# A change to a kernel

A Trainium2 kernel in raw Bass. Each change is traced through the code before it is run; then its result is given, and at the end why.

## The inputs

From the reference program:

~~~python
D_MODEL = 1024
BATCH = 1
SEQ = 256
DEPTH = 1
DEC_BATCH = 8
DEC_SEQ = 1
PAST_LEN = 2048
PAGE_SIZE = 128
CONV_CH = 384
CONV_WIDTH = 31
DIL_GROUPS = ((128, 1), (512, 4), (2048, 16))
DIL_HPG = 4
DIL_HEAD_DIM = 32
DIL_HEADS = 12
DIL_WIDTH = 384
MOBA_HEADS = 4
MOBA_HEAD_DIM = 64
MOBA_WIDTH = 256
MOBA_BLOCK = 256
MOBA_TOP_K = 3
MOBA_Q_CHUNK = 32
FF_HIDDEN = 4 * D_MODEL
N_BRANCH = 3
REL_BUCKETS = 32
REL_MAX_EXACT = 16
REL_MAX_DIST = 2048
N_ATT_HEADS = DIL_HEADS + MOBA_HEADS
NORM_EPS = 1e-6
IN_COLS = 2 * CONV_CH + 3 * DIL_WIDTH + 3 * MOBA_WIDTH + N_BRANCH * D_MODEL
kernel_name = 'gated_parallel_conv_dilated_moba_decoder_step'
F32 = jnp.float32
~~~

The reference program's inputs, by name, type and shape:

~~~text
x_prompt: float32 [1, 256, 1024]
x_sample: float32 [8, 1, 1024]
state_conv: float32 [1, 8, 30, 384]
state_dil_k0: float32 [1, 8, 128, 4, 32]
state_dil_v0: float32 [1, 8, 128, 4, 32]
state_dil_k1: float32 [1, 8, 512, 4, 32]
state_dil_v1: float32 [1, 8, 512, 4, 32]
state_dil_k2: float32 [1, 8, 2048, 4, 32]
state_dil_v2: float32 [1, 8, 2048, 4, 32]
cache_k: float32 [1, 160, 128, 4, 64]
cache_v: float32 [1, 160, 128, 4, 64]
page_table: int32 [8, 16]
rel_bias: float32 [32, 16]
norm_mix_g: float32 [1, 1024]
w_in: float32 [1, 1024, 5760]
b_gate: float32 [1, 3072]
conv_w: float32 [1, 31, 384]
conv_b: float32 [1, 384]
conv_ln_g: float32 [1, 384]
conv_ln_b: float32 [1, 384]
w_conv_out: float32 [1, 384, 1024]
dil_qn_g: float32 [1, 32]
dil_kn_g: float32 [1, 32]
w_dil_out: float32 [1, 128, 1024]
moba_qn_g: float32 [1, 64]
moba_kn_g: float32 [1, 64]
w_moba_out: float32 [1, 256, 1024]
w_out: float32 [1, 1024, 1024]
norm_ffn_g: float32 [1, 1024]
w_ff1: float32 [1, 1024, 4096]
w_ff2: float32 [1, 4096, 1024]
~~~

## The kernel

This version passes the check below. Parts that the changes do not touch are left out, as marked.

~~~python
from contextlib import ExitStack
import concourse.bass as bass
import numpy as np
from concourse import mybir
F32 = mybir.dt.float32
F32R = mybir.dt.float32r
I32 = mybir.dt.int32
U32 = mybir.dt.uint32
ALU = mybir.AluOpType
ACT = mybir.ActivationFunctionType
AX = mybir.AxisListType
P = 128
D = 1024
KD = D // P
SEQ, NS = 256, 8
T = SEQ + NS
C, KC, TAPS = 384, 3, 31
HALO = TAPS - 1
GROUPS = ((128, 1), (512, 4), (2048, 16))
NG, HPG, DH = 3, 4, 32
# ... lines 21 to 29 left out
TW = SEQ + P - 1
# ... lines 31 to 53 left out
POFF, _n = {}, 0
for _k, _w in (("g_mix", KD), ("g_ffn", KD), ("b_gate", 3 * KD), ("conv_w", KC * TAPS), ("conv_b", KC),
               ("ln_g", KC), ("ln_b", KC), ("dqn", 1), ("dkn", 1), ("mqn", 1), ("mkn", 1)):
    POFF[_k] = (_n, _n + _w)
    _n += _w
NPARAM = _n
# ... lines 60 to 64 left out
def shape_constants():
    c = np.zeros((P, NCONST), np.float32)
    p = np.arange(P)
    def put(name, a):
        lo, hi = OFF[name]
        c[:a.shape[0], lo:hi] = a.reshape(a.shape[0], hi - lo)
# ... lines 71 to 105 left out
def build_layer(nc, A, O):
    base = -(-nc.sbuf_base // 32) * 32
    room = nc.sbuf_usable_end - base
    scratch = nc.dram_tensor("bias_rows", [16, TW], F32).ap()
    with ExitStack() as ctx:
# ... lines 111 to 120 left out
        def sem(name):
            return ctx.enter_context(nc.semaphore(name))
        xT = sb("xT", [P, KD, T])
        const = sb("const", [P, NCONST])
        param = sb("param", [P, NPARAM])
        squ = sb("squ", [P, 2, T])
        rx = sb("rx", [P, T])
# ... lines 128 to 141 left out
        uext = sb("uext", [P, KC, HALO + SEQ])
        usx = sb("usx", [P, KC, NS, TAPS])
        ca = sb("ca", [P, KC, T])
        cb = sb("cb", [P, KC, T])
        csq = sb("csq", [P, KC, T], at=uext_at)
# ... lines 147 to 169 left out
        bias = sb("bias", [P, 92])
# ... lines 171 to 217 left out
        ps = ctx.enter_context(nc.psum_tensor("ps", [P, 8, 512], F32))
        def cst(name, rows=P):
            return const[0:rows, OFF[name][0]:OFF[name][1]]
        def par(name, k=0):
            return param[:, POFF[name][0] + k:POFF[name][0] + k + 1]
        ident, ones = cst("ident"), cst("ones")
        ps_s1 = ps[:, 4:6, :].rearrange("p a b -> p (a b)")
        first_in, const_in, page_in, hot_in, small_in, state_in = (sem(n) for n in (
            "first_in", "const_in", "page_in", "hot_in", "small_in", "state_in"))
        unit_in = [sem(f"unit_in{u}") for u in range(3)]
        x_in = [sem(f"x_in{t}") for t in range(3)]
        w_in = [sem(f"w_in{s}") for s in range(3)]
        wo_in = [sem(f"wo_in{s}") for s in range(2)]
        kv_in = [sem(f"kv_in{s}") for s in range(3)]
        e_in = [sem(f"e_in{s}") for s in range(2)]
        fw_in = [sem(f"fw_in{s}") for s in range(4)]
        rows_out, sv_in = sem("rows_out"), sem("sv_in")
        tab_clear, tab_in = sem("tab_clear"), sem("tab_in")
        stored, conv_stored, copied, y_stored = sem("stored"), sem("conv_stored"), sem("copied"), sem("y_stored")
        x_squared, x_std, x_scaled, h_turned, h_ready = (sem(n) for n in (
            "x_squared", "x_std", "x_scaled", "h_turned", "h_ready"))
        x_turned, x_out_dve, x_out_act = sem("x_turned"), sem("x_out_dve"), sem("x_out_act")
        rows_made, bias_made, bias_copied = sem("rows_made"), sem("bias_made"), sem("bias_copied")
        idx_ready = sem("idx_ready")
        whi_ready, wlo_ready, hin_hi, m_hi = sem("whi_ready"), sem("wlo_ready"), sem("hin_hi"), sem("m_hi")
        m_sum, inv_ready = sem("m_sum"), sem("inv_ready")
        z_done, z_evac = sem("z_done"), sem("z_evac")
        sq_ready, ms_done, std_done, qn_done = sem("sq_ready"), sem("ms_done"), sem("std_done"), sem("qn_done")
        rstd_done, expanded = sem("rstd_done"), sem("expanded")
# ... lines 247 to 253 stand in the diff
        route_ready, route_dot, sel_ready, sel_turned, selT_ready, sel_spread, sel_read = (sem(n) for n in (
            "route_ready", "route_dot", "sel_ready", "sel_turned", "selT_ready", "sel_spread", "sel_read"))
        mc_ready, mc_turned, dg_ready, max_spread, sub_ready, exp_done, sum_ready, den_dot, den_read = (
            sem(n) for n in ("mc_ready", "mc_turned", "dg_ready", "max_spread", "sub_ready", "exp_done",
                             "sum_ready", "den_dot", "den_read"))
        pvd_done, pvm_done, so_ready = sem("pvd_done"), sem("pvm_done"), sem("so_ready")
        vo_ready, vt_done, vd_copied = sem("vo_ready"), sem("vt_done"), sem("vd_copied")
        mean_done, xc_ready, csq_ready, var_done, cstd, cy_ready, cyn, csg, cact_ready = (sem(n) for n in (
            "mean_done", "xc_ready", "csq_ready", "var_done", "cstd", "cy_ready", "cyn", "csg", "cact_ready"))
        score_done, l_ready, p_exp, p_ready, pt_done, pt_evac, o_done, o_evac = (sem(n) for n in (
            "score_done", "l_ready", "p_exp", "p_ready", "pt_done", "pt_evac", "o_done", "o_evac"))
        gate_ready, br_done, br_read, m_ready = sem("gate_ready"), sem("br_done"), sem("br_read"), sem("m_ready")
        wo_done, x1_ready, x1_squared, x1_added, x1_summed, x1_std = (sem(n) for n in (
            "wo_done", "x1_ready", "x1_squared", "x1_added", "x1_summed", "x1_std"))
        h_hi, h_lo = sem("h_hi"), sem("h_lo")
        hi_ready, lo_ready, ff_done, bank_free = (sem(n) for n in (
            "hi_ready", "lo_ready", "ff_done", "bank_free"))
        ahi_ready, ra_ready, a_ready = sem("ahi_ready"), sem("ra_ready"), sem("a_ready")
        y_added, y_turned, y_evac = sem("y_added"), sem("y_turned"), sem("y_evac")
# ... lines 273 to 289 left out
        NAT = ([("q", U_MQ + t, 384 + P * t) for t in range(2)] + [("k", U_MK + t, 384 + P * t) for t in range(2)]
               + [("v", U_MV + t, 384 + P * t) for t in range(2)] + [("q", U_DQ + t, P * t) for t in range(3)]
               + [("v", U_DV + t, P * t) for t in range(3)] + [("k", U_DK + t, P * t) for t in range(3)]
               + [("s", t, 0) for t in range(3)] + [("u", t, P * t) for t in range(3)])
        N_V, N_U = 10, 16
        IT_SK, IT_V, ITEMS = NS, NS + 1, 2 * NS + 1
        SLOT = [0, 1, 2, 0, 1, 2, 0, 1] + [0] + [1, 0] * 4
        kv_parts = [1] * 8 + [3] + [1] * 8
        kv_arrived = [16 * sum(kv_parts[k] for k in range(s + 1) if SLOT[k] == SLOT[s]) for s in range(ITEMS)]
        SPREAD_BANK = [4, 4, 5, 5] * 2 + [6, 4, 5, 6, 4, 5, 6, 4]
        SPREAD_WAITS = [0] * 4 + [2, 2, 4, 4] + [0, 6, 8, 9, 10, 11, 12, 13]
        NAT_AT = {3.5: (0, 1), 10: (2, 3), 11: (4,), 12: (5,), 15: (6, 7), 17: (8,), 18: (9,), 19: (10, 11),
                  20: (12,), 21: (13, 14), 21.5: (15, 16), 22: (17,), 22.5: (18,), 23: (19,), 25: (20,)}
        SPREAD_AT = {4: (0, 1, 2, 3), 13: (4, 5), 17: (6, 7), 26: (8, 9, 10), 27: (11, 12, 13), 28: (14, 15)}
        SCORES_AT = {30.5: 0, 34: 1, 37.5: 2, 41: 3}
        EXP_AT = {32: 0, 35: 1, 39: 2, 42: 3}
        TURN_AT = {33.5: 0, 36.5: 1, 40.5: 2, 43.5: 3}
        VALUES_AT = {35: 0, 38.5: 1, 42.5: 2}
        NEW_AT, ROUTE_AT, TURN_SEL_AT, SPREAD_SEL_AT, TURN_MAX_AT, SPREAD_MAX_AT, EXPS_AT = 24, 26, 27, 28, 30, 31, 31
# ... lines 309 to 314 stand in the diff
        state = [(A[f"state_dil_k{g}"], A[f"state_dil_v{g}"], O[f"dk{g}_s"], O[f"dv{g}_s"]) for g in range(3)]
        def raw_unit(u, low=False):
            if u < NU:
                part = raw3(u // 3, rawlo if low else raw)
            else:
                part = out_part((u - NU) // 3, wo_lo if low else wo_raw)
            return part[:, :, u % 3 * P:(u % 3 + 1) * P]
        def weights1(slot, u):
            return fraw[slot][:, :].rearrange("p (k n) -> p k n", n=2 * P)[:, :, u * P:(u + 1) * P]
        def weights2(slot, u):
            return fraw[slot][:, u * D:(u + 1) * D].rearrange("p (k n) -> p k n", n=P)
        block = ctx.enter_context(nc.Block())
        def spread_bank(n):
            half = n % 2 * MW if n < NS else 0
            return ps[:, SPREAD_BANK[n], half:half + (MW if n < NS else 384)]
# ... lines 330 to 336 stand in the diff
            return (7, 6, 7)[q - BATCHES[BATCH[q]][0]]
        def reversed_tiles(ap):
            return ap.rearrange("p (t c) -> p t c", c=P)[:, :, ::-1]
        def load_bias(eng, h):
            src = bass.AP(scratch.tensor, h * TW, [[1, P], [HPG * TW, 4], [1, 256]])
            eng.dma_start(ebias[:, h % 2], src).then_inc(e_in[h % 2], 16)
        @block.sync
        def _(sp):
            xp = A["x_prompt"].rearrange("b (t p) d -> p (b t) d", p=P)
            sp.dma_start(xnat[0:NS, 2, :], A["x_sample"].rearrange("b t d -> (b t) d")).then_inc(x_in[2], 16)
            for t in range(2):
                sp.dma_start(xnat[:, t], xp[:, t]).then_inc(x_in[t], 16)
            def load(c):
                if c >= 3:
                    last = c - 3
                    if last < 15:
                        sp.wait_ge(z_done, 3 * last + 3)
                    if c == BR0:
                        sp.wait_ge(pvd_done, 1)
# ... lines 356 to 377 left out
            def copy_state(n):
                for g in (1, 2):
                    w = GROUPS[g][0]
                    for src, dst in ((state[g][0], state[g][2]), (state[g][1], state[g][3])):
                        a = src.rearrange("l n w h e -> (l n) (w h e)")[bass.ds(n, 1), P:w * P]
                        b = dst.rearrange("l n w h e -> (l n) (w h e)")[bass.ds(n, 1), 0:(w - 1) * P]
                        sp.dma_start(b, a).then_inc(copied, 16)
            for c in list(range(BR0)) + [BR1, BR0, WO0]:
# ... lines 386 to 391 left out
                if c == 10:
                    sp.wait_ge(nat_evac, N_V)
                    for g, (w, _) in enumerate(GROUPS):
                        t0 = 0 if w > P else 1
                        for src, o in ((knat, O[f"dk{g}_p"]), (vnat, O[f"dv{g}_p"])):
                            sp.dma_start(o.rearrange("l b (t p) h e -> p (l b t) (h e)", p=P),
                                         src[:, t0:2, g * P:(g + 1) * P]).then_inc(stored, 16)
# ... lines 399 to 401 left out
                    for src, o in ((knat, O["k_p"]), (vnat, O["v_p"])):
                        sp.dma_start(o.rearrange("l b (t p) h e -> p (l b t) (h e)", p=P),
                                     src[:, :, 384:640]).then_inc(stored, 16)
# ... lines 405 to 407 left out
                if c == 11:
                    sp.wait_ge(nat_evac, N_U)
# ... lines 410 to 417 left out
                if c == 14:
                    sp.wait_ge(z_done, 39)
                    for g, (w, dil) in enumerate(GROUPS):
                        src = state[g][1].rearrange("l n (i d) h e -> i d (l n) (h e)", d=dil)
                        sp.dma_start(stv[:, g], src[:, 0]).then_inc(sv_in, 16)
# ... lines 423 to 428 left out
            def load_ff(i, s, second):
                if second:
                    c = i * 4 + s
                    src = w2_v[:, (s % 2) * 16:(s % 2) * 16 + 16, bass.ds(i * 256 + (s // 2) * P, P)]
                    sp.dma_start(fraw[s][:, :].rearrange("p (k n) -> p k n", n=P), src).then_inc(fw_in[s], 16)
                else:
                    src = w1_v[:, :, bass.ds(i * 1024 + s * 256, 256)]
                    sp.dma_start(fraw[s][:, :].rearrange("p (k n) -> p k n", n=256), src).then_inc(fw_in[s], 16)
            sp.wait_ge(br_done, KD)
            for s in range(4):
# ... lines 439 to 441 left out
                if s == 2:
                    for src, dst in ((state[0][0], state[0][2]), (state[0][1], state[0][3])):
                        a = src.rearrange("l n w h e -> (l n) (w h e)")[:, P:P * P]
# ... lines 445 to 482 left out
        def _(pool):
# ... lines 484 to 495 left out
            pool.memset(uext[:, :, 0:HALO], 0.0).then_inc(padded, 1)
            pool.memset(smp[:, NS * ROWS * MH:], 0.0).then_inc(padded, 1)
            pool.memset(sdp[:, NG * 32:], 0.0).then_inc(padded, 1)
# ... lines 499 to 501 left out
            def load_kv(s):
# ... lines 503 to 511 left out
                if s == IT_SK:
                    for g, (w, dil) in enumerate(GROUPS):
                        src = state[g][0].rearrange("l n (i d) h e -> i d (l n) (h e)", d=dil)
                        pool.dma_start(stk[:, g], src[:, 0]).then_inc(kv_in[SLOT[s]], 16)
# ... lines 516 to 519 left out
                                            ).then_inc(kv_in[SLOT[s]], 16)
            def low(u):
                pool.wait_ge(whi_ready, u + 1)
                pool.tensor_tensor(raw_unit(u, True), raw_unit(u), whi[u % WR][:, :, :].bitcast(F32), ALU.subtract
                                   ).then_inc(wlo_ready, 1)
            def new_products():
                pool.wait_ge(z_evac, U_B)
                pool.wait_ge(qn_done, len(QK))
                pool.tensor_tensor(pnd[:, :, :], qkv[:, U_DQ:U_DQ + 3, SEQ:T], qkv[:, U_DK:U_DK + 3, SEQ:T], ALU.mult).then_inc(new_prod, 1)
                pool.tensor_tensor(pnm[:, :, :], qkv[:, U_MQ:U_MQ + 2, SEQ:T], qkv[:, U_MK:U_MK + 2, SEQ:T], ALU.mult).then_inc(new_prod, 1)
                pool.wait_ge(new_prod, 2)
                a = pnd[:, :, :].rearrange("p g n -> p (g n)").unsqueeze(2).broadcast_to([P, NG * NS, HPG])
                b = cst("hmask").unsqueeze(1).broadcast_to([P, NG * NS, HPG])
                pool.tensor_tensor(rnd[:, :, :], a, b, ALU.mult).then_inc(new_ready, 1)
                a = pnm[:, :, :].unsqueeze(3).broadcast_to([P, 2, NS, MH])
                b = cst("mmask").rearrange("p (t h) -> p t h", t=2).unsqueeze(2).broadcast_to([P, 2, NS, MH])
                pool.tensor_tensor(rnm[:, :, :, :], a, b, ALU.mult).then_inc(new_ready, 1)
            def gate_sample():
                pool.wait_ge(z_evac, U_G)
# ... lines 539 to 546 stand in the diff
                    load_kv(KV_AT[u])
                if u == U_G + 3:
                    new_products()
                if u == U_G + 2:
                    gate_sample()
                    gate_prompt(0)
                if u == U_G + 3:
                    gate_prompt(1)
                    gate_prompt(2)
        @block.tensor
        def _(pe):
            def warm():
                pe.wait_ge(first_in, 16)
                for _ in range(WARM):
                    pe.matmul(ps[:, KD - 1, 0:P], ident, ident, start=True, stop=True)
            def turn_x():
                pe.wait_ge(x_in[2], 16)
                for i in range(KD):
                    ins = pe.transpose(ps[:, 4, i * NS:(i + 1) * NS], xnat[0:NS, 2, i * P:(i + 1) * P], ident[0:NS, 0:NS])
                ins.then_inc(x_turned, 1)
                for t in range(2):
                    pe.wait_ge(x_in[t], 16)
                    for i in range(KD):
                        at = i % 2 * SEQ + t * P
# ... lines 571 to 637 left out
            def natural(i):
# ... lines 639 to 644 left out
                elif i > 3:
                    pe.wait_ge(nat_evac, sum(x[0] != "q" for x in NAT[:i - 1]))
# ... lines 647 to 653 left out
                if kind in "qkv":
                    ins = pe.transpose(ps[0:NS, bank, 256:384], qkv[:, u, SEQ:T], ident)
# ... lines 656 to 660 left out
                else:
                    pe.wait_ge(u_ready, u + 2)
                    pe.transpose(ps[0:HALO, bank, 0:P], uext[:, u, SEQ:SEQ + HALO], ident)
                    ins = pe.transpose(ps[0:NS, bank, 256:384], usx[:, u, :, HALO], ident)
                ins.then_inc(nat_done, 1)
            def spread_query(n):
# ... lines 667 to 672 left out
                lo, hi = (384, 640) if n < NS else (0, 384)
                sel = pickq[:, n % NS:n % NS + 1].broadcast_to([2 * DH, P])
                pe.matmul(spread_bank(n), sel, q2[:, lo:hi], start=True, stop=True).then_inc(qb_done, 1)
# ... lines 676 to 723 left out
            def sums(i):
                if i == 0:
                    pe.wait_ge(exp_done, 3)
                    pe.wait_ge(padded, 3)
# ... lines 728 to 742 left out
            def conv_mean():
                pe.wait_ge(conv_done, 1)
                for t in range(KC):
                    ins = pe.matmul(ps[:, 2, 0:T], ones, ca[:, t], start=t == 0, stop=t == KC - 1)
                ins.then_inc(mean_done, 1)
            def conv_var():
                pe.wait_ge(csq_ready, 1)
                for t in range(KC):
                    ins = pe.matmul(ps[:, 2, 0:T], ones, csq[:, t], start=t == 0, stop=t == KC - 1)
                ins.then_inc(var_done, 1)
            def scores(h):
                if h == 0:
                    pe.wait_ge(prod_done, 2 * NS)
                    pe.wait_ge(nat_evac, N_U)
                else:
                    pe.wait_ge(pt_evac, 3 * h)
                r = slice(h * DH, (h + 1) * DH)
                for g in range(NG):
                    pe.matmul(ps[:, 6, g * P:(g + 1) * P], qkv[r, U_DQ + g, 0:P], qkv[r, U_DK + g, 0:P],
                              start=True, stop=True)
                for g in range(NG):
                    pe.matmul(ps[:, 4 + g // 2, g % 2 * SEQ:g % 2 * SEQ + SEQ], qkv[r, U_DQ + g, P:SEQ], qkv[r, U_DK + g, 0:SEQ],
                              start=True, stop=True)
                r = slice(h % 2 * ME, (h % 2 + 1) * ME)
                pe.matmul(ps[:, 6, 384:512], qkv[r, U_MQ + h // 2, 0:P], qkv[r, U_MK + h // 2, 0:P], start=True, stop=True)
                pe.matmul(ps[:, 5, SEQ:512], qkv[r, U_MQ + h // 2, P:SEQ], qkv[r, U_MK + h // 2, 0:SEQ],
                          start=True, stop=True).then_inc(score_done, 1)
            def turn_probs(h):
                pe.wait_ge(p_ready, 4 * (h + 1))
                for b in range(12):
                    ins = pe.transpose(ps[:, 4 + b // 4, (b % 4) * P:(b % 4 + 1) * P], logits[:, b * P:(b + 1) * P], ident)
                    if b % 4 == 3:
                        ins.then_inc(pt_done, 1)
            def values_prompt(h):
                pe.wait_ge(pt_evac, 3 * (h + 1))
                if h >= 1:
                    pe.wait_ge(o_evac, 2 * h)
                else:
                    pe.wait_ge(conv_step[2], TAPS)
                def run(out, steps):
                    for k, (lhsT, b) in enumerate(steps):
                        ins = pe.matmul(out, lhsT, probT[:, b * P:(b + 1) * P], start=k == 0, stop=k == len(steps) - 1)
                    return ins
                out = ps[h * DH:(h + 1) * DH, 3, :]
                v = [[vnat[:, t, g * P + h * DH:g * P + (h + 1) * DH] for t in range(2)] for g in range(NG)]
                run(out[:, 0:P], [(v[g][0], g) for g in range(NG)])
                run(out[:, P:256], [(v[g][t], 3 + 2 * g + t) for g in range(NG) for t in range(2)])
                out = ps[h % 2 * ME:(h % 2 + 1) * ME, 3, :]
                v = [vnat[:, t, 384 + h * ME:384 + (h + 1) * ME] for t in range(2)]
                run(out[:, 256:384], [(v[0], 9)])
                run(out[:, 384:512], [(v[t], 10 + t) for t in range(2)]).then_inc(o_done, 1)
            def branches(i):
                if i == 0:
                    pe.wait_ge(so_ready, 2)
                    pe.wait_ge(o_evac, 8)
                    pe.wait_ge(z_evac, NU)
                    pe.wait_ge(w_in[BR1 % 3], arrived[BR1])
                if i >= 2:
                    pe.wait_ge(br_read, i - 1)
                b0 = 3 * (i % 2)
                cols = slice(i * P, (i + 1) * P)
                pe.matmul(ps[:, b0, 0:T], rawb(BR1)[:, 0, cols], oT[:, 0], start=True, stop=True)
# ... lines 805 to 809 left out
                for t in range(KC):
                    ins = pe.matmul(ps[:, b0 + 2, 0:T], rawb(BR0)[:, t, cols], ca[:, t], start=t == 0, stop=t == KC - 1)
# ... lines 812 to 816 left out
            def sum_x1():
                pe.wait_ge(x1_added, KD - 2)
                pe.matmul(ps[:, 0, 0:T], ones, rx[:, :], start=True, stop=False)
                pe.wait_ge(x1_squared, KD)
                pe.matmul(ps[:, 0, 0:T], ones, squ[:, (KD - 1) % 2], start=False, stop=True).then_inc(x1_summed, 1)
# ... lines 822 to 825 left out
            def extras(at):
                for q in EXPAND_AT.get(at, ()):
# ... lines 828 to 830 left out
                for i in NAT_AT.get(at, ()):
                    natural(i)
                for n in SPREAD_AT.get(at, ()):
# ... lines 834 to 915 left out
        def _(sc):
            sc.dma_start(const[:, 0:NFIRST], A["const"][:, 0:NFIRST]).then_inc(first_in, 16)
            sc.dma_start(param[:, :], A["param"]).then_inc(small_in, 16)
            sc.wait_ge(first_in, 16)
            sc.activation(ssx[:, 6:7], cst("eps"), ACT.Sqrt)
            for k, t in enumerate((2, 0, 1)):
# ... lines 922 to 925 left out
                sc.activation(ssx[0:n, 3 + t:4 + t], ssx[0:n, t:t + 1], ACT.Sqrt, bias=cst("eps", n), scale=1.0 / D
                              ).then_inc(x_std, 1)
            sc.wait_ge(small_in, 16)
            def tables_out():
# ... lines 930 to 932 left out
                sc.copy(bias[:, :], ps[:, 3, 0:92]).then_inc(bias_copied, 2)
            def x_out(b):
                sc.wait_ge(x_turned, b + 2)
                sc.copy(xT[:, 2 * b:2 * b + 2, 0:SEQ], ps[:, b, :].rearrange("p (a c) -> p a c", a=2)
# ... lines 937 to 953 left out
            for i in range(KD):
                sc.wait_ge(h_turned, i + 1)
                sc.activation(acts[0][:, i], ps[:, H_BANK[i], 0:T], ACT.Copy, scale=par("g_mix", i)).then_inc(hin_hi, 1)
# ... lines 957 to 960 left out
            def take(j):
# ... lines 962 to 967 left out
                if j in Q_UNITS:
                    zr = reversed_tiles(z[:, 0:SEQ])
                    sc.activation(square(q)[:, 0:SEQ].rearrange("p (t c) -> p t c", c=P), zr, ACT.Square)
                    sc.activation(square(q)[:, SEQ:T], z[:, SEQ:T], ACT.Square).then_inc(sq_ready, 1)
                    sc.copy(qkv[:, j, 0:SEQ].rearrange("p (t c) -> p t c", c=P), zr)
                    sc.copy(qkv[:, j, SEQ:T], z[:, SEQ:T]).then_inc(z_evac, 1)
# ... lines 974 to 984 left out
                elif j < U_G:
                    sc.copy(ca[:, j - U_A], z).then_inc(z_evac, 1)
                else:
                    sc.activation(gate_tile(j - U_G), z, ACT.Identity, bias=par("b_gate", j - U_G)).then_inc(z_evac, 1)
            def deviation(b):
# ... lines 990 to 993 left out
                sc.activation(stdc[0:r, b % 2], ps[0:r, 6, 0:T], ACT.Sqrt, bias=cst("eps", r)).then_inc(std_done, 1)
            def natural_out(i):
# ... lines 996 to 1010 left out
                if kind == "s":
                    sc.copy(usx[:, u, :, 0:HALO], ps[:, bank, 0:240].rearrange("p (n t) -> p n t", n=NS)
                            ).then_inc(nat_evac, 1)
                else:
                    off = {"k": 0, "v": 640, "u": 1280}[kind] + col
                    sc.copy(snat[:, off:off + P], ps[0:NS, bank, 256:384]).then_inc(nat_evac, 1)
# ... lines 1017 to 1023 left out
                if SUMS[i] == "d":
                    sc.wait_ge(pvd_done, 1)
                else:
                    sc.wait_ge(pvm_done, n)
                if i:
                    sc.wait_ge(vt_done, i)
                if i and SUMS[i - 1] == "d":
                    sc.copy(vd_t[:, :], ps[:, 7, 64:96]).then_inc(vd_copied, 1)
                sc.copy(vo[:, :], ps[:, 7, 256:512]).then_inc(vo_ready, 1)
            def conv_square():
                sc.wait_ge(xc_ready, KC)
                sc.activation(csq[:, :, :], cb[:, :, :], ACT.Square).then_inc(csq_ready, 1)
            def conv_deviation():
                sc.wait_ge(var_done, 1)
                sc.activation(rx[:, :], ps[:, 2, 0:T], ACT.Sqrt, bias=cst("eps"), scale=1.0 / C).then_inc(cstd, 1)
            def conv_affine():
                sc.wait_ge(cy_ready, 1)
                for t in range(KC):
                    sc.activation(ca[:, t], cb[:, t], ACT.Identity, bias=par("ln_b", t), scale=par("ln_g", t)
# ... lines 1043 to 1048 stand in the diff
                    sc.activation(logits[:, lo:hi], logits[:, lo:hi], ACT.Exp, bias=nmax[:, k:k + 1],
                                  accum_out=psum_[:, k:k + 1]).then_inc(p_exp, 1)
            def prompt_scale(h):
                sc.wait_ge(inv_ready, h + 1)
                for k, (lo, hi) in enumerate(((0, 384), (384, 1152), (1152, 1280), (1280, 1536))):
                    sc.activation(logits[:, lo:hi], logits[:, lo:hi], ACT.Copy, scale=pinv[:, k:k + 1]
                                  ).then_inc(p_ready, 1)
            def probs_out(h):
                if h == 0:
                    sc.wait_ge(conv_stored, 16 * 3)
                for b in range(3):
                    sc.wait_ge(pt_done, 3 * h + b + 1)
                    if h >= 1 and b == 0:
                        sc.wait_ge(o_done, h)
                    sc.copy(probT[:, b * 512:(b + 1) * 512], ps[:, 4 + b, :]).then_inc(pt_evac, 1)
            def outputs_out(h):
                sc.wait_ge(o_done, h + 1)
                r = slice(h * DH, (h + 1) * DH)
                sc.copy(oT[r, 0, 0:SEQ].rearrange("p (t c) -> p t c", c=P), reversed_tiles(ps[r, 3, 0:256])).then_inc(o_evac, 1)
                r = slice(h % 2 * ME, (h % 2 + 1) * ME)
                sc.copy(oT[r, 1 + h // 2, 0:SEQ].rearrange("p (t c) -> p t c", c=P), reversed_tiles(ps[r, 3, 256:512])).then_inc(o_evac, 1)
            for j in range(NU):
                take(j)
                if j in MEAN_AT:
                    deviation(MEAN_AT[j])
                if j + WR < NU:
                    high(j + WR)
                if j + 0.5 in MEAN_AT:
                    deviation(MEAN_AT[j + 0.5])
                for at in (j, j + 0.5):
                    for i in NAT_AT.get(at, ()):
                        natural_out(i)
                    if at == 6:
                        tables_out()
                    if at in EXP_AT:
                        prompt_exp(EXP_AT[at])
                        prompt_scale(EXP_AT[at])
                    if at in TURN_AT:
                        probs_out(TURN_AT[at])
                    if at in VALUES_AT:
# ... lines 1089 to 1094 stand in the diff
                        conv_square()
                    if at == VAR_CONV_AT:
                        conv_deviation()
            conv_affine()
            outputs_out(3)
            def high_merged(i):
                sc.wait_ge(m_sum, i + 1)
                sc.copy(acts[0][:, i], mtmp[:, i % 2, 0]).then_inc(m_hi, 1)
            gv = gates[:, :, :].rearrange("p (b i) t -> p b i t", b=3)
            for i in range(KD):
                sc.activation(gv[:, :, i], gv[:, :, i], ACT.Sigmoid).then_inc(gate_ready, 1)
                if 1 <= i <= WR:
                    high(NU + i - 1)
                if i >= 2:
                    high_merged(i - 2)
            high_merged(KD - 2)
            high_merged(KD - 1)
            def high_ff1(i, u):
                s, n = (u // 2) % 4, u // 8
# ... lines 1114 to 1122 left out
            for i in range(KD):
                sc.wait_ge(x1_ready, i + 1)
                sc.activation(hs[0][:, i], xT[:, i], ACT.Copy, scale=par("g_ffn", i)).then_inc(h_hi, 1)
                if i == 0:
                    sc.activation(rx[:, :], xT[:, 0], ACT.Square).then_inc(x1_squared, 1)
                else:
                    if i >= 3:
                        sc.wait_ge(x1_added, i - 2)
                    sc.activation(squ[:, i % 2], xT[:, i], ACT.Square).then_inc(x1_squared, 1)
# ... lines 1132 to 1137 left out
            sc.activation(rx[:, :], ps[:, 0, 0:T], ACT.Sqrt, bias=cst("eps"), scale=1.0 / D).then_inc(x1_std, 1)
# ... lines 1139 to 1172 left out
        def _(v):
# ... lines 1174 to 1179 left out
            v.tensor_copy(xT[:, :, SEQ:T], ps[:, 4, 0:KD * NS].rearrange("p (i n) -> p i n", n=NS)).then_inc(x_out_dve, 1)
            v.wait_ge(page_in, 16)
            v.wait_ge(first_in, 16)
            v.tensor_scalar(pidx[:, :], ptab[:, :], float(PAGE // ROWS), cst("sub8"), ALU.mult, ALU.add
# ... lines 1184 to 1189 left out
            for b in (2, 3):
                v.wait_ge(x_turned, b + 2)
                v.tensor_copy(xT[:, 2 * b:2 * b + 2, 0:SEQ], ps[:, b, :].rearrange("p (a c) -> p a c", a=2)
                              ).then_inc(x_out_dve, 1)
            v.wait_ge(small_in, 16)
            for i in range(KD):
                v.wait_ge(h_turned, i + 1)
                v.wait_ge(hin_hi, i + 1)
                v.scalar_tensor_tensor(acts[1][:, i], ps[:, H_BANK[i], 0:T], par("g_mix", i), acts[0][:, i].bitcast(F32),
# ... lines 1199 to 1204 left out
            def norm_heads(q):
                u = QK[q]
                g = par("mqn" if q < 2 else "mkn" if q < 4 else "dqn" if q < 7 else "dkn")
# ... lines 1208 to 1215 left out
                                q2[0:NS, col:col + P].bitcast(F32), ALU.subtract).then_inc(q_split, 1)
            def score_cache(n):
                k = kv[SLOT[n]][:, :].rearrange("p (r c) -> p r c", c=MW)
                v.wait_ge(kv_in[SLOT[n]], kv_arrived[n])
                v.wait_ge(qb_done, n // 2 * 2 + 2)
                q = spread_bank(n).unsqueeze(1).broadcast_to([P, ROWS, MW])
                v.tensor_tensor(k, k, q, ALU.mult).then_inc(prod_done, 1)
            def sum_heads(n):
                v.wait_ge(prod_done, n + 1)
                v.tensor_reduce(sm[:, n], kv[SLOT[n]][:, :].rearrange("p (a e) -> p a e", e=ME), AX.X, ALU.add
                                ).then_inc(kred_done, 1)
            def score_state(lo, hi):
                v.wait_ge(kv_in[SLOT[IT_SK]], kv_arrived[IT_SK])
                for n in range(lo, hi):
                    v.wait_ge(qb_done, NS + n + 1)
                    v.tensor_tensor(stk[:, :, n], stk[:, :, n],
                                    spread_bank(NS + n).rearrange("p (g c) -> p g c", g=NG), ALU.mult
                                    ).then_inc(prod_done, 1)
                if hi == NS:
# ... lines 1235 to 1244 stand in the diff
                            v.wait_ge(padded, 1)
                            v.wait_ge(nat_evac, N_U)
                            v.tensor_scalar(acc, src, w[:, c, 0:1], par("conv_b", c), ALU.mult, ALU.add
                                            ).then_inc(conv_step[c], 1)
                        else:
                            v.wait_ge(conv_step[c], k)
                            v.scalar_tensor_tensor(ca[:, c, 0:SEQ] if k == TAPS - 1 else acc, src, w[:, c, k:k + 1], acc,
                                                   ALU.mult, ALU.add).then_inc(conv_step[c], 1)
            def sample_taps():
                v.wait_ge(nat_evac, N_U)
                v.wait_ge(u_ready, 1)
                w = param[:, POFF["conv_w"][0]:POFF["conv_w"][1]].rearrange("p (c k) -> p c k", c=KC)
                for c in range(KC):
                    step(v.tensor_tensor(usx[:, c], usx[:, c], w[:, c:c + 1, :].broadcast_to([P, NS, TAPS]), ALU.mult))
                step(v.tensor_reduce(ca[:, :, SEQ:T], usx[:, :, :, :], AX.X, ALU.add))
                b = param[:, POFF["conv_b"][0]:POFF["conv_b"][1]].unsqueeze(2).broadcast_to([P, KC, NS])
                for c in range(KC):
                    v.wait_ge(conv_step[c], TAPS)
                v.tensor_tensor(ca[:, :, SEQ:T], ca[:, :, SEQ:T], b, ALU.add).then_inc(conv_done, 1)
            def nh(ap):
                return ap.rearrange("p (n h) -> p n h", h=4)
            def rows_n(lo, width):
                return bias[:, lo:lo + width].unsqueeze(1).broadcast_to([P, NS, width])
            def new_rows():
                v.wait_ge(new_dot, 1)
                v.wait_ge(bias_copied, 2)
                for g in range(4):
                    cols = slice(g * 32, g * 32 + 32)
                    v.scalar_tensor_tensor(nh(ln[:, cols]), nh(ps[:, 7, cols]), s_d if g < NG else s_m,
                                           rows_n(76 + 4 * g, 4), ALU.mult, ALU.add).then_inc(new_read, 1)
            def route_sums():
                v.wait_ge(kred_done, NS)
                v.tensor_reduce(rt[:, :].rearrange("p (n h) -> p n h", h=MH),
                                sm[:, :, :].rearrange("p n (r h) -> p n h r", h=MH), AX.X, ALU.add).then_inc(route_ready, 1)
                v.wait_ge(route_ready, 1)
                step(v.scalar_tensor_tensor(sm[:, :, :], sm[:, :, :], s_m, rows_n(0, 64), ALU.mult, ALU.add))
            def state_logits():
                v.wait_ge(kred_done, NS + 1)
                for g in range(NG):
                    cols = slice(g * 32, g * 32 + 32)
                    ins = v.scalar_tensor_tensor(nh(sd[:, cols]), nh(sd[:, cols]), s_d, rows_n(64 + 4 * g, 4),
                                                 ALU.mult, ALU.add)
# ... lines 1287 to 1290 left out
            def select_blocks():
# ... lines 1292 to 1298 left out
                for k in range(1, TOPK):
                    step(v.scalar_tensor_tensor(selb[:, :], io, topf[:, k:k + 1], selb[:, :], ALU.is_equal, ALU.add))
                v.tensor_scalar(selb[:, :], selb[:, :], -NEG, NEG, ALU.mult, ALU.add).then_inc(sel_ready, 1)
# ... lines 1302 to 1304 left out
            def cache_maxima():
# ... lines 1306 to 1308 left out
                v.tensor_tensor(m4, m4, mask, ALU.add).then_inc(sel_read, 1)
# ... lines 1310 to 1329 left out
            def sample_sums():
                v.wait_ge(exp_done, 3)
                v.tensor_reduce(ssum[:, 0:32], sd.rearrange("p (g m) -> p m g", g=NG), AX.X, ALU.add
                                ).then_inc(sum_ready, 1)
                v.tensor_reduce(nh(ssum[:, 32:64]), sm[:, :, :].rearrange("p n (r h) -> p n h r", h=MH), AX.X, ALU.add
                                ).then_inc(sum_ready, 1)
                step(v.tensor_reduce(lmax[:, :], ln[:, 0:96].rearrange("p (g m) -> p m g", g=NG), AX.X, ALU.add))
            def sample_denominators():
                v.wait_ge(den_dot, 1)
                v.tensor_tensor(gmx[:, 0:32], ps[:, 2, 0:32], lmax[:, :], ALU.add)
                v.tensor_tensor(gmx[:, 32:64], ps[:, 2, 32:64], ln[:, 96:128], ALU.add).then_inc(den_read, 1)
                v.wait_ge(den_read, 1)
                step(v.reciprocal(rden[:, :], gmx[:, :]))
            def outputs_dilated():
                v.wait_ge(vd_copied, 1)
                vd = qkv[:, U_DV:U_DV + 3, SEQ:T].unsqueeze(3).broadcast_to([P, NG, NS, HPG])
                t1v = t1[:, :, :].rearrange("p g (n h) -> p g n h", h=HPG)
                step(v.tensor_tensor(t1v, ln[:, 0:96].rearrange("p (g n h) -> p g n h", g=NG, h=HPG), vd, ALU.mult))
                step(v.tensor_reduce(lmax[:, :], t1[:, :, :].rearrange("p g m -> p m g"), AX.X, ALU.add))
                step(v.tensor_tensor(lmax[:, :], lmax[:, :], vd_t[:, :], ALU.add))
# ... lines 1350 to 1352 left out
                v.tensor_reduce(oT[:, 0, SEQ:T], nh(lmax[:, :]), AX.X, ALU.add).then_inc(so_ready, 1)
            def outputs_moba():
                v.wait_ge(vt_done, NS + 1)
                vm = qkv[:, U_MV:U_MV + 2, SEQ:T].unsqueeze(3).broadcast_to([P, 2, NS, MH])
# ... lines 1357 to 1359 left out
                step(v.tensor_tensor(t2[:, :, :], t2[:, :, :], ps[:, 7, 0:64].rearrange("p (t m) -> p t m", t=2), ALU.add))
# ... lines 1361 to 1363 left out
                v.tensor_reduce(oT[:, 1:3, SEQ:T], t2v, AX.X, ALU.add).then_inc(so_ready, 1)
            def conv_center():
                v.wait_ge(mean_done, 1)
                for t in range(KC):
                    v.scalar_tensor_tensor(cb[:, t], ps[:, 2, 0:T], -1.0 / C, ca[:, t], ALU.mult, ALU.add
                                           ).then_inc(xc_ready, 1)
            def conv_scale():
                v.wait_ge(cstd, 1)
                step(v.reciprocal(rx[:, :], rx[:, :]))
                v.tensor_tensor(cb[:, :, :], cb[:, :, :], rx[:, :].unsqueeze(1).broadcast_to([P, KC, T]), ALU.mult
                                ).then_inc(cy_ready, 1)
            def conv_swish():
                v.wait_ge(csg, 1)
                v.tensor_tensor(ca[:, :, :], ca[:, :, :], csq[:, :, :], ALU.mult).then_inc(cact_ready, 1)
            def prompt_logits(h):
# ... lines 1379 to 1385 left out
                v.scalar_tensor_tensor(logits[:, 0:384].rearrange("p (g c) -> p g c", g=NG),
                                       ps[:, 6, 0:384].rearrange("p (g c) -> p g c", g=NG), s_d, e[:, 0:3, P:256],
                                       ALU.mult, ALU.add)
                v.scalar_tensor_tensor(logits[:, 384:1152].rearrange("p (g c) -> p g c", g=NG),
                                       ps_s1[:, 0:768].rearrange("p (g c) -> p g c", g=NG), s_d, e[:, 0:3, :],
                                       ALU.mult, ALU.add)
                v.scalar_tensor_tensor(logits[:, 1152:1280], ps[:, 6, 384:512], s_m, e[:, 3, P:256], ALU.mult, ALU.add)
                step(v.scalar_tensor_tensor(logits[:, 1280:1536], ps[:, 5, SEQ:512], s_m, e[:, 3, :], ALU.mult, ALU.add))
                for k, (lo, hi) in enumerate(((0, 384), (384, 1152), (1152, 1280), (1280, 1536))):
                    ins = v.tensor_reduce(nmax[:, k:k + 1], logits[:, lo:hi], AX.X, ALU.max, negate=True)
# ... lines 1396 to 1416 left out
            norm_heads(4)
            norm_heads(5)
            score_cache(3)
            norm_heads(6)
            sum_heads(3)
            query_low(6)
            query_low(7)
            invert(3)
            score_cache(4)
            query_low(8)
            sum_heads(4)
            norm_heads(7)
            norm_heads(8)
            score_cache(5)
            norm_heads(9)
            sum_heads(5)
            score_cache(6)
            sum_heads(6)
            score_cache(7)
# ... lines 1436 to 1468 stand in the diff
            prompt_probs(3)
            conv_scale()
            sample_denominators()
            outputs_dilated()
            conv_swish()
            outputs_moba()
            def merge(i):
                v.wait_ge(br_done, i + 1)
                v.wait_ge(gate_ready, i + 1)
                if i >= 2:
                    v.wait_ge(m_ready, i - 1)
                b0 = 3 * (i % 2)
                g = gates[:, :, :].rearrange("p (b i) t -> p b i t", b=3)[:, :, i]
                mt = mtmp[:, i % 2]
                v.tensor_tensor(mt, ps[:, b0:b0 + 3, 0:T], g, ALU.mult).then_inc(br_read, 1)
                v.wait_ge(br_read, i + 1)
                step(v.tensor_tensor(mt[:, 0], mt[:, 0], mt[:, 1], ALU.add))
                v.tensor_tensor(mt[:, 0], mt[:, 0], mt[:, 2], ALU.add).then_inc(m_sum, 1)
            def low_merged(i):
# ... lines 1488 to 1495 left out
            def low_x1(k):
                v.wait_ge(h_hi, k + 1)
                v.scalar_tensor_tensor(hs[1][:, k], xT[:, k], par("g_ffn", k), hs[0][:, k].bitcast(F32),
# ... lines 1499 to 1504 left out
            for i in range(KD):
                v.wait_ge(wo_done, i + 1)
                v.tensor_tensor(xT[:, i], xT[:, i], ps[:, 6 + i % 2, 0:T], ALU.add).then_inc(x1_ready, 1)
                if i:
                    low_x1(i - 1)
                if i >= 2:
# ... lines 1511 to 1513 left out
                    v.tensor_tensor(rx[:, :], rx[:, :], squ[:, (i - 1) % 2], ALU.add).then_inc(x1_added, 1)
# ... lines 1515 to 1522 left out
            step(v.reciprocal(rinv[:, :], rx[:, :]))
# ... lines 1524 to 1542 left out
            def add_residual(i, m):
                v.wait_ge(ff_done, i * 8 + 4 * m + 40)
                v.tensor_tensor(yT[:, m:m + 1], xT[:, bass.ds(i * 2 + m, 1)], ps[:, 4 + m:5 + m, 0:T], ALU.add
# ... lines 1546 to 1559 left out
_OUTS = [("y_prompt", (1, SEQ, D)), ("y_sample", (NS, 1, D)), ("conv_p", (1, 1, HALO, C)), ("conv_s", (1, NS, HALO, C))] \
    + [(f"d{x}{g}_p", (1, 1, min(GROUPS[g][0], SEQ), HPG, DH)) for g in range(NG) for x in "kv"] \
    + [(f"d{x}{g}_s", (1, NS, GROUPS[g][0], HPG, DH)) for g in range(NG) for x in "kv"] \
    + [("k_p", (1, 1, SEQ, MH, ME)), ("v_p", (1, 1, SEQ, MH, ME)), ("k_s", (1, NS, 1, MH, ME)), ("v_s", (1, NS, 1, MH, ME))]
def kernel(**inputs):
# ... lines 1565 to 1570 left out
    a["param"] = np.concatenate(
        [cols(inputs["norm_mix_g"], KD), cols(inputs["norm_ffn_g"], KD), cols(inputs["b_gate"], 3 * KD),
         np.asarray(inputs["conv_w"])[0].reshape(TAPS, KC, P).transpose(2, 1, 0).reshape(P, KC * TAPS),
         cols(inputs["conv_b"], KC), cols(inputs["conv_ln_g"], KC), cols(inputs["conv_ln_b"], KC)]
# ... lines 1575 to 1586 left out
    return tuple(r.results[0][f"out_{n}"] for n, _ in _OUTS)
~~~

## The check

Each version is built for the chip and then run in the instruction-level simulator with its race detector on. The run must end, and the outputs must be finite and agree with the reference within bounds. A version can fail by a data race, a semaphore race, a deadlock, NaN or inf, wrong values, a read of memory that it has not written, or a refusal by the build. The simulator fills memory that was never written with NaN and refuses most reads of bytes that still belong to an earlier tile.

## Change 1, to the kernel above

~~~diff
--- before.py
+++ after.py
@@ -247,7 +247,7 @@
         q2_clear, q2_hi, q_split, pick_ready = sem("q2_clear"), sem("q2_hi"), sem("q_split"), sem("pick_ready")
         nat_done, nat_evac = sem("nat_done"), sem("nat_evac")
         qb_done, prod_done, kred_done = sem("qb_done"), sem("prod_done"), sem("kred_done")
-        padded, u_ready, conv_done = sem("padded"), sem("u_ready"), sem("conv_done")
+        padded, u_ready, conv_done, tap_ready = sem("padded"), sem("u_ready"), sem("conv_done"), sem("tap_ready")
         conv_step = [sem(f"conv_step{c}") for c in range(KC)]
         dve = sem("dve_step")
         new_prod, new_ready, new_dot, new_read = sem("new_prod"), sem("new_ready"), sem("new_dot"), sem("new_read")
@@ -309,6 +309,8 @@
         SUMS = ["m0", "m1", "m2", "m3", "m4", "m5", "d", "m6", "m7"]
         SUMS_AT = {32: 0, 33.5: 1, 35.5: 2, 37: 3, 39: 4, 40.5: 5, 42: 6, 43: 7, 44: 8}
         MEAN_CONV_AT, VAR_CONV_AT, DEN_AT = 41, 42.5, 43.5
+        TAP_AT = {23 + k / 2: k for k in range(TAPS)}
+        ADD_AT = {25 + k: tuple(x for x in (2 * k, 2 * k + 1) if 0 < x < TAPS) for k in range((TAPS + 1) // 2)}
         KV_AT = {2: 0, 3: 1, 5: 2, 10: 3, 13: 4, 16: 5, 18: 6, 21: 7, 25: 8, 28: 9, 31: 10, 33: 11, 35: 12, 37: 13, 39: 14,
                  41: 15, 42: 16}
         s_d, s_m = DH ** -0.5, ME ** -0.5
@@ -330,7 +332,9 @@
         def gate_tile(i):
             return gates[:, (i + 2 * KD) % (3 * KD)]
         def taps_at(c):
-            return ps[:, 3, 0:SEQ] if c == 2 else ps[:, 2, c * SEQ:(c + 1) * SEQ]
+            return ps[:, 2, c * SEQ:(c + 1) * SEQ]
+        def tap_buffer(k):
+            return rx[:, 0:SEQ] if k % 3 == 2 else squ[:, k % 3, 0:SEQ]
         def square(q):
             return rx[:, :] if q % 3 == 2 else squ[:, q % 3]
         def expand_bank(q):
@@ -539,8 +543,14 @@
                 pool.tensor_tensor(usx[:, :, :, HALO], ca[:, :, SEQ:T], cb[:, :, SEQ:T], ALU.mult).then_inc(u_ready, 1)
             def gate_prompt(c):
                 pool.tensor_tensor(uext[:, c, HALO:], ca[:, c, 0:SEQ], cb[:, c, 0:SEQ], ALU.mult).then_inc(u_ready, 1)
+            def add_tap(k):
+                pool.wait_ge(tap_ready, k)
+                pool.wait_ge(conv_step[2], k)
+                pool.tensor_tensor(ca[:, 2, 0:SEQ], ca[:, 2, 0:SEQ], tap_buffer(k), ALU.add).then_inc(conv_step[2], 1)
             for u in range(NU + KD):
                 low(u)
+                for k in ADD_AT.get(u, ()):
+                    add_tap(k)
                 if u == 0:
                     pool.dma_start(hot[:, :], A["hot"]).then_inc(hot_in, 16)
                 if u in KV_AT:
@@ -1043,6 +1053,17 @@
                                   ).then_inc(cyn, 1)
                 sc.wait_ge(cyn, KC)
                 sc.activation(csq[:, :, :], ca[:, :, :], ACT.Sigmoid).then_inc(csg, 1)
+            def tap(k):
+                w = param[:, POFF["conv_w"][0] + 2 * TAPS + k:POFF["conv_w"][0] + 2 * TAPS + k + 1]
+                src = uext[:, 2, k:k + SEQ]
+                if k == 0:
+                    sc.wait_ge(u_ready, KC + 1)
+                    sc.wait_ge(padded, 1)
+                    sc.activation(ca[:, 2, 0:SEQ], src, ACT.Identity, bias=par("conv_b", 2), scale=w).then_inc(conv_step[2], 1)
+                    return
+                if k >= 4:
+                    sc.wait_ge(conv_step[2], k - 2)
+                sc.activation(tap_buffer(k), src, ACT.Copy, scale=w).then_inc(tap_ready, 1)
             def prompt_exp(h):
                 sc.wait_ge(l_ready, h + 1)
                 for k, (lo, hi) in enumerate(((0, 384), (384, 1152), (1152, 1280), (1280, 1536))):
@@ -1089,6 +1110,8 @@
                         outputs_out(VALUES_AT[at])
                     if at == EXPS_AT:
                         exps()
+                    if at in TAP_AT:
+                        tap(TAP_AT[at])
                     if at in SUMS_AT:
                         sums_out(SUMS_AT[at])
                     if at == MEAN_CONV_AT:
@@ -1235,10 +1258,10 @@
                     v.wait_ge(prod_done, 2 * NS)
                     v.tensor_reduce(sd, stk[:, :, :, :].rearrange("p g n (h e) -> p (g n h) e", e=DH), AX.X, ALU.add
                                     ).then_inc(kred_done, 1)
-            def taps(cs, lo, hi):
+            def taps(lo, hi):
                 w = param[:, POFF["conv_w"][0]:POFF["conv_w"][1]].rearrange("p (c k) -> p c k", c=KC)
                 for k in range(lo, hi):
-                    for c in cs:
+                    for c in range(2):
                         src, acc = uext[:, c, k:k + SEQ], taps_at(c)
                         if k == 0:
                             v.wait_ge(u_ready, KC + 1)
@@ -1436,33 +1459,33 @@
             sum_heads(7)
             new_rows()
             route_sums()
-            taps((2,), 0, 3)
+            taps(0, 2)
             select_blocks()
-            taps((2,), 3, 6)
+            taps(2, 3)
             score_state(0, 3)
             selection_row()
             score_state(3, NS)
             cache_maxima()
             state_logits()
-            taps((2,), 6, 9)
+            taps(3, 5)
             spread_maxima()
-            taps((2,), 9, 12)
+            taps(5, 6)
             subtract_maxima()
-            taps((2,), 12, 15)
+            taps(6, 8)
             prompt_logits(0)
-            taps((2,), 15, 23)
+            taps(8, 12)
             prompt_probs(0)
             sample_sums()
-            taps((2,), 23, TAPS)
-            taps((0, 1), 0, 8)
+            taps(12, 14)
+            taps(14, 17)
             prompt_logits(1)
-            taps((0, 1), 8, 12)
+            taps(17, 20)
             prompt_probs(1)
-            taps((0, 1), 12, 20)
+            taps(20, 24)
             prompt_logits(2)
-            taps((0, 1), 20, 24)
+            taps(24, 27)
             prompt_probs(2)
-            taps((0, 1), 24, TAPS)
+            taps(27, TAPS)
             sample_taps()
             prompt_logits(3)
             conv_center()
~~~

### Trace

1. Hunks in order.
 - Semaphore `tap_ready` is added.
 - `TAP_AT` puts tap k at loop position 23 + k/2. `ADD_AT` puts adds 2j and 2j+1 at Pool trip u = 25 + j.
 - `taps_at` loses its bank 3 case. `tap_buffer(k)` names `squ[:,0]`, `squ[:,1]` or `rx` by k % 3.
 - Pool gains `add_tap`, called after `low(u)`. It reads and writes `ca[:,2,0:SEQ]` and increments `conv_step[2]`.
 - ScalarE gains `tap(k)`: k = 0 writes `ca[:,2]` and increments `conv_step[2]`; other k write a buffer and increment `tap_ready`.
 - The ScalarE loop calls `tap` after `outputs_out` and `exps`, before `sums_out`.
 - VectorE `taps` covers c = 0 and 1 only, and the call ranges are respread.

2. Do the VectorE ranges still cover 0..30? They run 0-2, 2-3, 3-5, 5-6, 6-8, 8-12, 12-14, 14-17, 17-20, 20-24, 24-27, 27-31. Every k appears once, in order. The channel 0 and 1 chains still finish in `ca[:, c, 0:SEQ]` at k = 30, with `conv_step[c]` at 31.

3. Operands of the new instructions. ScalarE reads `uext`, a [P,1] column of `param`, and the bias column from SBUF, and writes SBUF in fp32. Pool adds two SBUF tensors, [128,256] each, and touches no PSUM. This respects the Trainium skill's rule that GpSimd cannot access PSUM. `par("conv_b", 2)` and the weight column lie in `param`, for which ScalarE has already waited through `small_in`.

4. Does tap 0 overwrite `ca[:,2]` while Pool still reads it? `gate_prompt(2)` reads `ca[:,2,0:SEQ]` and increments `u_ready`. `gate_sample` plus three prompt gates make four increments, and tap 0 has `sc.wait_ge(u_ready, KC + 1)`, that is 4. That orders the overwrite after the read. The halo zeros are covered by `sc.wait_ge(padded, 1)`, since the first of Pool's `padded` memsets is the `uext` one. If completions on Pool could overlap, 1 might not name that memset, but the memsets come long before the gates.

5. Could tap 0 at position 23 stop the machine? It needs Pool's trip u = 24, which runs `gate_prompt(1)` and `gate_prompt(2)`. Trip 24 starts with `low(24)`, needing `whi_ready` 25. ScalarE's `high(j + WR)` at j = 23 or before supplies it for any WR of at least 1, and it stands before the tap in the same trip. Natural item 19, at position 23, already needs `u_ready` 3 from that same Pool trip. Nothing blocks here.

6. Buffer ring. Tap 1 uses `squ[:,1]`, tap 2 `rx`, tap 3 `squ[:,0]`, tap 4 `squ[:,1]` again. Tap 4 waits `conv_step[2]` ≥ 2: tap 0 gives 1 and add 1 gives 2, so the reader of `squ[:,1]` is finished. Tap 16 waits for 14, which is add 13, and 13 % 3 = 16 % 3 = 1. Tap 30 waits for 28, add 27, and both use `squ[:,0]`. The ring holds. The earlier use of these buffers by `square(q)` depends on where `MEAN_AT` places the last deviation, which is left out.

7. Add side. Add k waits `tap_ready` ≥ k and `conv_step[2]` ≥ k, so `tap_ready` cannot run ambiguous, with ScalarE its only writer. `conv_step[2]` is raised first by ScalarE and then by Pool, each step waiting for the former one, ending at 1 + 30 = 31. The count matches `TAPS`.

8. Who still waits on `conv_step[2]`? `sample_taps` waits for 31. On the tensor engine, `values_prompt(0)` keeps `pe.wait_ge(conv_step[2], TAPS)`. That wait protected bank 3 when channel 2 accumulated there; the hunks leave it. When is 31 reached now? Add 30 is Pool's trip u = 40 and needs `tap_ready` 30, which is ScalarE's tap 30 at 23 + 15 = 38.

9. What needs `values_prompt(0)`? `VALUES_AT = {35: 0, ...}` makes ScalarE run `outputs_out(0)` at position 35, with `sc.wait_ge(o_done, h + 1)`, that is `o_done` ≥ 1. The printed increment of `o_done` is the last matmul of `values_prompt`. So does ScalarE reach tap 30 before it waits there?

10. Run the ScalarE stream. Position 34.5 issues tap 23. Position 35 issues `prompt_exp(1)` and `prompt_scale(1)`, then `outputs_out(0)`, and only afterwards `tap(TAP_AT[35])`, which is tap 24. At that wait `tap_ready` has reached at most 23, so Pool can perform adds up to 23 and `conv_step[2]` can reach at most 1 + 23 = 24. `values_prompt(0)` needs 31. Taps 24 to 30, at positions 35 to 38, stand behind the blocked wait, and ScalarE's stream is in order; the Trainium skill calls its queue strict FIFO.

11. Does anything else raise either semaphore? VectorE's `taps` now loops `for c in range(2)`, so it increments `conv_step[0]` and `conv_step[1]` only. The cycle is therefore closed: ScalarE `outputs_out(0)` → `o_done` 1 → tensor `values_prompt(0)` → `conv_step[2]` 31 → Pool add 24 and later → `tap_ready` 24 → ScalarE tap 24, behind the first wait. In the version before, VectorE finished channel 2 just ahead of `prompt_logits(1)`, independent of ScalarE's position 35.

12. Remaining places. `csq` shares the bytes of `uext`, which ScalarE now reads in taps. `conv_square` waits on `xc_ready`, behind `conv_done`, which needs `conv_step[2]` at 31, so all adds and taps would precede it. Bank 2 is now taken by channels 0 and 1 earlier; `conv_mean` and the denominators come later, but other users of bank 2 lie in left-out lines. The later use of `rx` in `conv_deviation` is behind `var_done`, hence also behind the taps.

13. Weighing. The cycle in steps 8 to 11 depends on no timing: every schedule that reaches position 35 stops there, with `conv_step[2]` at 24 or less. The open questions about early reuse of `squ`/`rx` and of bank 2 rest on unseen lines and are only possible faults. The forecast is a deadlock.

Verdict before the run: it deadlocks (chance of passing: 3 in 100).

### Result

The version deadlocked.

~~~text
DeadlockException: Deadlock detected!
simulate(): machine quiescent with 44 timeline(s) still parked — deadlock:
  core 0 I-2104: parked on SemWait { wait: SyncWait { sync_type: semaphore, id: 175, ant_name: Some("conv_step2"), wait_mode: sem_ge_imm, wait_value: Some(31), wait_reg: None }, receive_overhead_ns: 29 }
  core 0 I-221: parked on SemWait { wait: SyncWait { sync_type: semaphore, id: 152, ant_name: Some("z_done"), wait_mode: sem_ge_imm, wait_value: Some(39), wait_reg: None }, receive_overhead_ns: 0 }
  core 0 I-4022: parked on SemWait { wait: SyncWait { sync_type: semaphore, id: 218, ant_name: Some("o_done"), wait_mode: sem_ge_imm, wait_value: Some(1), wait_reg: None }, receive_overhead_ns: 8 }
[cut]
~~~

## Trying a fix

Step 11 closes this cycle. I-2104, parked on `conv_step2` for 31, is the stale wait in `values_prompt(0)`; I-4022, waiting for `o_done` 1, is `outputs_out(0)`. Channel 2 has left bank 3, so the repair drops that wait instead of moving taps.

~~~diff
--- before.py
+++ after.py
@@ -788,6 +788,4 @@
                 if h >= 1:
                     pe.wait_ge(o_evac, 2 * h)
-                else:
-                    pe.wait_ge(conv_step[2], TAPS)
                 def run(out, steps):
                     for k, (lhsT, b) in enumerate(steps):
~~~

`values_prompt(0)` then needs only `pt_evac` 3, raised at position 33.5, so `outputs_out(0)` finishes and taps 24 to 30 follow. That same wait orders bank 3 after ScalarE's `tables_out`. Tap 0's wait for `u_ready` 4 comes behind `new_products` and its `qn_done` wait, which likely covers `squ` and `rx`. The risk left is a hidden user of bank 2, or a Pool cache load that holds up an add. Chance of passing: 82 in 100.

The patched version passed the check.

In the simulator no wait on `conv_step[2]` was needed before `values_prompt(0)`; the patched version was not run on a chip. The patch cures the fault, adds no order, and gives up no part of the change; the values may now overlap the last channel 2 taps. Its forecast guessed at left-out lines for `squ`, `rx`, bank 2 and the cache loads. Dropping the wait also rests on left-out lines for any user of bank 3 besides channel 2 and `tables_out`. A pass shows no fault there in the simulator. No printed line shows another place to mend.

## Why change 1 failed

A wait may not demand a step that stands behind another wait which only the waiting engine can release, and can release only later, behind its own wait: each engine issues in program order, and the Trainium skill calls the ScalarE queue strict FIFO. Before the change, VectorE finished channel 2 without waiting on `o_done`, so the wait could be met, and it kept the values out of bank 3 while that channel accumulated there. A chip would hang too (not run).

The trace in hindsight. The forecast was right. Steps 8 to 11 decided it and hold, except for one side remark in step 11: VectorE did not finish channel 2 "just ahead of `prompt_logits(1)`". In the earlier order `taps((0, 1), 0, 8)` stood between them; the ring does not depend on this. Step 5 passed over `new_products()`, which precedes those gates in trip 24. Step 6's early use of `squ`/`rx` and step 12's bank 2 rested on left-out lines. The patched version keeps both and passes, so they cause no failure in the simulator; that says nothing of a chip. No second fault showed.

To carry over. When a chain of steps moves to another engine, look up every remaining wait on its semaphore and check that the steps its count needs, on every engine that feeds them, stand behind no wait which that consumer can release only later. Drop a wait only when the moved chain no longer uses the guarded buffer and nothing else rests on the order that the wait gives.
